# A change to a kernel

A Trainium2 kernel in Tile. Each change is traced through the code before it is run; then its result is given, and at the end why.

## The inputs

From the reference program:

~~~python
D_MODEL = 1024
BATCH = 1
SEQ = 512
DEPTH = 2
N_META = 16
D_ATTN = 512
D_REC = 512
D_MIX = D_ATTN + D_REC
ATTN_HEADS = 4
ATTN_HEAD_DIM = 64
V_HEAD_DIM = 2 * ATTN_HEAD_DIM
ROPE_DIM = ATTN_HEAD_DIM // 4
ROPE_THETA = 500000.0
REC_BLOCKS = 8
REC_BLOCK_DIM = D_REC // REC_BLOCKS
CONV_WIDTH = 4
LRU_C = 8.0
D_FF = -(-8 * D_MODEL // (3 * 256)) * 256
Q_BLOCK = 128
EPS = 1e-6
N_IN = 3 * D_ATTN + 2 * D_REC
CHUNK = 64
QBLOCK = 128
MIX_WIDTH = D_MODEL
HEAD_DIM = 64
CONV_WIDTH_2 = MIX_WIDTH // 4
CONV_K = 3
ATT_WIDTH = (MIX_WIDTH - CONV_WIDTH_2) // 2
DSA_HEADS = ATT_WIDTH // HEAD_DIM
CHK_HEADS = ATT_WIDTH // HEAD_DIM
ROPE_DIM_2 = HEAD_DIM // 4
IDX_HEADS = 8
IDX_DIM = 32
IDX_ROPE_DIM = IDX_DIM // 4
TOPK_MAX = 256
BAND_CHUNKS = 8
REL_CLIP = 128
REL_SIZE = (CHUNK - 1) + REL_CLIP + 1
MEM_LEN = 256
MEM_HEADS = 4
MEM_HEAD_DIM = D_MODEL // MEM_HEADS
D_FF_2 = 4 * D_MODEL
LN_EPS = 1e-5
ALPHA = (2.0 * DEPTH) ** 0.25
BETA = (8.0 * DEPTH) ** -0.25
def setup_inputs(seed=0):
    out = dict(first_inputs(seed))
    for name, value in second_inputs(seed + 1).items():
        if name != "x":
            out[name + "_2"] = value
    return out
def setup_inputs(seed=0):
    import zlib
    import numpy as np
    out = dict(_drawn_inputs(seed))
    spreads = {}
    factors = {'q_norm_g': 3.429, 'k_norm_g': 3.094, 'lambda_q2': 2.729, 'b_rg': 8.0, 'b_ig': 8.0}
    for name, (base, spread) in spreads.items():
        noise = np.random.default_rng([zlib.crc32(name.encode()), seed]).standard_normal(out[name].shape)
        drawn = base * np.exp(spread * noise) if base else spread * noise
        out[name] = __import__('jax').numpy.asarray(drawn.astype(out[name].dtype))
    for name, factor in factors.items():
        out[name] = (out[name] * factor).astype(out[name].dtype)
    return out
~~~

## The kernel

This version passes the check below. Parts that the changes do not touch are left out, as marked.

~~~python
import itertools
import math
from contextlib import ExitStack
import concourse.bass as bass
import concourse.tile as tile
from concourse import mybir
from concourse._compat import with_exitstack
F32 = mybir.dt.float32
F32R = mybir.dt.float32r
BF = mybir.dt.bfloat16
I32 = mybir.dt.int32
AF = mybir.ActivationFunctionType
OP = mybir.AluOpType
AX = mybir.AxisListType
D = 1024
S = 512
NM = 16
T = S + NM
FF1 = 2816
FF2 = 4096
SWAP = [i + 8 if i < 8 else i - 8 if i < 16 else i for i in range(32)]
G_MIX, G_FFN, QG, KG, SUB, CW, CB, BRG, BIG, LRU, RECG, LAM = 0, 8, 16, 17, 18, 19, 35, 39, 43, 47, 51, 55
N_PAR1 = 59
C_ID, C_BLK, C_MASK = 0, 128, 130
C_COS = C_MASK + 240
C_SIN = C_COS + T
C_INV = C_SIN + T
N_CST = C_INV + 4
LN_G, LN_B, CW2 = 0, 24, 48
N_PAR2 = 54
ALPHA = 4.0 ** 0.25
TWO_PI = (6.28125, float.fromhex("0x1.fb4p-10"), 2 * math.pi - 6.28125 - float.fromhex("0x1.fb4p-10"))
SWAP4 = [i + 4 if i < 4 else i - 4 if i < 8 else i for i in range(32)]
RSQRT = (0.7235756368277992, -0.8286977591370136, 0.7162484347877347, -0.6910104446405826)
LOW = -1e30
TAKEN = -3e38
@with_exitstack
def both_blocks(ctx: ExitStack, tc: tile.TileContext, xT, cst, par1, w1in, w1out, w1gu, w1dn, wgate,
                memT, pos, par2, rel, w2in, w2mix, w2mq, w2mkv, w2mo, w2f1, w2f2, out):
    nc = tc.nc
    consts = ctx.enter_context(tc.tile_pool(name="consts", bufs=1))
    wpool = ctx.enter_context(tc.tile_pool(name="w", bufs=1))
    res = ctx.enter_context(tc.tile_pool(name="res", bufs=1))
    psum = ctx.enter_context(tc.tile_pool(name="psum", bufs=1, space=bass.MemoryType.PSUM))
    BANKS = {"mm": 3, "sc": 2, "tr": 1, "av": 1, "bc": 1}
    EXTRA = {"mix1": None, "ff1": None, "mix2": "tr", "cross": "tr", "ff2": None}
    extra, turns = None, {}
    ALL = [(0, 264), (264, 528)]
    REAL = [(16, 528)]
    h = []
    for k in range(8):
        h.append(res.tile([128, T], F32, name=f"h{k}"))
    cs = consts.tile([128, C_COS], F32)
    ct = consts.tile([128, N_CST - C_COS], F32)
    xa = [(res.tile([128, T], F32R, name=f"xh{k}"), res.tile([128, T], F32R, name=f"xl{k}")) for k in range(8)]
    ident = cs[:, C_ID:C_ID + 128]
    blk = cs[:, C_BLK:C_BLK + 2]
    ones = consts.tile([128, 128], F32)
    nc.vector.memset(ones, 1.0 / D)
    one2 = consts.tile([128, 2], F32)
    nc.vector.memset(one2, 1.0)
    ident_b = consts.tile([128, 128], BF)
    mask_b = consts.tile([128, 240], BF)
    cos1, sin1 = ct[:, :T], ct[:, T:2 * T]
    inv = ct[:, 2 * T:]
    def f(ap):
        return ap.bitcast(F32)
    def weight(src, kt=8):
        raw = wpool.tile([128, 8, 128], F32, name="wraw", bufs=3)
        nc.sync.dma_start(raw[:, :kt], src)
        hi = wpool.tile([128, 8, 128], F32R, name="whi", bufs=3)
        nc.scalar.copy(hi[:, :kt], raw[:, :kt])
        lo = wpool.tile([128, 8, 128], F32R, name="wlo", bufs=3)
        nc.vector.tensor_sub(lo[:, :kt], raw[:, :kt], f(hi[:, :kt]))
        return hi, lo
    def mm3(ps, wh, wl, xh, xl, first, last):
        nc.tensor.matmul(ps, wh, xh, start=first, stop=False)
        nc.tensor.matmul(ps, wh, xl, start=False, stop=False)
        nc.tensor.matmul(ps, wl, xh, start=False, stop=last)
    def bank(name):
        n = turns[name] = turns.get(name, 0) + 1
        if name == extra and n % (BANKS[name] + 1) == 0:
            name = "bc"
        return psum.tile([128, 512], F32, name=name, bufs=BANKS[name])
    def share(part):
        nonlocal extra
        extra = EXTRA[part]
    def proj(w, xs, spans):
        got = []
        for a, b in spans:
            ps = bank("mm")
            for k, (xh, xl) in enumerate(xs):
                mm3(ps[:, :b - a], w[0][:, k], w[1][:, k], xh[:, a:b], xl[:, a:b], k == 0, k == len(xs) - 1)
            got.append((ps[:, :b - a], a, b))
        return got
    def split(hi, lo, x):
        nc.scalar.copy(hi, x)
        nc.vector.tensor_sub(lo, x, f(hi))
    def pieces(p, hi, lo, scale):
        nc.scalar.activation(hi, p, AF.Copy, scale=scale)
        nc.vector.scalar_tensor_tensor(lo, p, scale, f(hi), op0=OP.mult, op1=OP.subtract)
    def rsqrt(pool, v, rows, n):
        y = pool.tile([128, 16], F32, name="nwy", bufs=3)
        t = pool.tile([128, 16], F32, name="nwt", bufs=3)
        v, y, t = v[:rows, :n], y[:rows, :n], t[:rows, :n]
        nc.vector.tensor_scalar(y.bitcast(I32), v.bitcast(I32), -0.5, 1597463007.0, op0=OP.mult, op1=OP.add)
        u = pool.tile([128, 16], F32, name="nwu", bufs=3)[:rows, :n]
# ... lines 108 to 115 left out
    def rnorm(pool, xs, a, b, rhs, n, eps):
        c = rhs.shape[1]
        ch = 88 if (b - a) % 88 == 0 else 128
        J = (b - a) // ch
        ps = bank("av")
        for j in range(J):
            for e, x in enumerate(xs):
                nc.tensor.matmul(ps[:ch, 2 * j:2 * j + 2], x[:, a + ch * j:a + ch * j + ch], rhs[:, :2], start=e == 0,
                                 stop=e == len(xs) - 1)
        v = pool.tile([128, 16], F32, name="nwv", bufs=3)
        nc.vector.tensor_scalar(v[:ch, :2 * J], ps[:ch, :2 * J], 1.0 / n, eps, op0=OP.mult, op1=OP.add)
        y = rsqrt(pool, v, ch, 2 * J)
        got = []
        per = J if J * ch <= 512 else J // 2
        if rhs is blk:
            rep = pool.tile([128, 12, 64], F32, name="nrep", bufs=1)
            nc.scalar.copy(rep[:ch, :2 * J], y[:, :, None].to_broadcast([ch, 2 * J, 64]))
        for j0 in range(0, J, per):
            ps = bank("bc")
            for j in range(j0, j0 + per):
                src = rep[:ch, 2 * j:2 * j + 2].rearrange("p a b -> p (a b)") if rhs is blk else \
                    y[:, 2 * j:2 * j + 1].to_broadcast([ch, 128])
                nc.tensor.transpose(ps[:, ch * (j - j0):ch * (j - j0 + 1)], src, ident[:ch, :ch])
            got.append((ps[:, :ch * per], a + ch * j0, a + ch * (j0 + per)))
        return got
    def sumsq(pool, tiles, a, b):
        acc = pool.tile([128, T], F32, name="ss_acc", bufs=1)
        sq = pool.tile([128, T], F32, name="ss_sq", bufs=1)
        for i, t in enumerate(tiles):
            o = sq if i else acc
            nc.gpsimd.tensor_mul(o[:, a:b], t[:, a:b], t[:, a:b])
            if i:
                nc.gpsimd.tensor_add(acc[:, a:b], acc[:, a:b], sq[:, a:b])
        return [acc]
    WOUT = ((0, 1, 2, 3, 4, 5, 6, 7),)
    PAIRS = 3
    TOPK = (1, 2, 3)
    STEPS2 = ('I', 'V', 'i1', 'i2', 'i3', 'Q1', 'Q0', 'K', 'Q2', 'C0', 'd0', 'A00', 'C1', 'A01', 'p', 'A10', 'A11', 'C2', 'v0', 'd2', 'v1', 'p', 'p', 'd3', 'A20', 'd1', 'A21')
    STEPS1 = ("q01", "a0", "q2", "a1", "g01", "q3", "a2", "g2", "a3", "g3")
    QROWS = [(0, 16)] + [(16 + 128 * i, 144 + 128 * i) for i in range(4)]
    KEYS = [128, 256, 384, 512, 528]
    for l in range(2):
        share("mix1")
        lam_init = 0.8 - 0.6 * math.exp(-0.3 * l)
        late = REAL if l == 1 else ALL
        l0 = late[0][0]
        with ExitStack() as lay:
            small = lay.enter_context(tc.tile_pool(name="small", bufs=1))
            par = small.tile([128, N_PAR1], F32)
            nc.sync.dma_start(par, par1[l])
            def col(c):
                return par[:, c:c + 1]
            def prep(gain, a, b):
                for k in range(8):
                    hi, lo = xa[k]
                    nc.scalar.activation(hi[:, a:b], h[k][:, a:b], AF.Copy, scale=col(gain + k))
                    nc.vector.scalar_tensor_tensor(lo[:, a:b], h[k][:, a:b], col(gain + k), f(hi[:, a:b]),
                                                   op0=OP.mult, op1=OP.subtract)
            w0 = None
            if l == 0:
                w0 = weight(w1in[l, 12])
                for k in range(8):
                    nc.sync.dma_start(h[k], xT[k])
                nc.sync.dma_start(cs, cst[:, :C_COS])
                nc.vector.tensor_copy(ident_b, ident)
                nc.vector.tensor_copy(mask_b, cs[:, C_MASK:])
            prep(G_MIX, 0, T)
            if l == 0:
                with tc.tile_pool(name="first", bufs=1) as fp:
                    acc = fp.tile([128, T], F32)
                    for k in range(8):
                        sq = fp.tile([128, T], F32, name="sq", bufs=3)
                        nc.scalar.activation(sq if k else acc, h[k], AF.Square)
                        if k:
                            nc.vector.tensor_add(acc, acc, sq)
                    rows = rnorm(small, [acc], 0, T, one2, D, 1e-6)
            else:
                rows = rnorm(small, sumsq(small, h, 0, T), 0, T, one2, D, 1e-6)
            rbc = small.tile([128, T], F32, name="rbc", bufs=1)
            for p, a, b in rows:
                nc.scalar.copy(rbc[:, a:b], p)
            lt = small.tile([128, 8], F32)
            nc.vector.tensor_mul(lt[:, 0:1], col(LAM), col(LAM + 1))
# ... lines 199 to 205 left out
            gs = small.tile([128, 10], F32)
# ... lines 207 to 209 left out
            lc = small.tile([128, 9, 4], F32)
            L = par[:, LRU:LRU + 4]
# ... lines 212 to 226 left out
            with ExitStack() as mixer:
                actb = mixer.enter_context(tc.tile_pool(name="actb", bufs=1))
                at = mixer.enter_context(tc.tile_pool(name="at", bufs=1))
                with ExitStack() as recs:
                    rec = recs.enter_context(tc.tile_pool(name="rec", bufs=1, side="right"))
                    wg = wpool.tile([128, 8, 128], F32, name="wraw", bufs=3)
                    nc.sync.dma_start(wg, wgate[l])
                    wgh = rec.tile([128, 8, 128], F32R)
                    wgl = rec.tile([128, 8, 128], F32R)
# ... lines 236 to 239 left out
                    for i in range(4):
                        w = weight(w1in[l, 12 + i]) if i or w0 is None else w0
                        xr = rec.tile([128, T + 3], F32, name="xr", bufs=1)
# ... lines 243 to 245 left out
                        xc = rec.tile([128, T], F32, name="xc", bufs=1)
# ... lines 247 to 250 left out
                        xch = rec.tile([128, T], F32R, name="xch", bufs=1)
                        xcl = rec.tile([128, T], F32R, name="xcl", bufs=1)
                        split(xch, xcl, xc)
                        rg = rec.tile([128, T], F32, name="rg", bufs=1)
                        ig = rec.tile([128, T], F32, name="ig", bufs=1)
# ... lines 256 to 263 left out
                        d = rec.tile([128, T], F32, name="d", bufs=1)
# ... lines 265 to 273 left out
                        hh = at.tile([128, T], F32, name=f"hh{i}", bufs=1)
# ... lines 275 to 277 left out
                odd = odds.enter_context(tc.tile_pool(name="odd", bufs=1, side="right"))
                heads, mix = {}, [None] * 8
                def qkv(hd):
                    pool = at if hd % 2 == 0 else odd
                    qs = pool.tile([128, 2, T], F32R, name="qs", bufs=1)
                    k1 = pool.tile([128, 2, T], F32R, name="k1", bufs=1)
                    k2 = pool.tile([128, 2, T], F32R, name="k2", bufs=1)
                    for m, gain, spans in ((4 + hd, col(KG), ALL), (hd, gs[:, 0:1], late)):
                        w = weight(w1in[l, m])
                        raw = at.tile([128, T], F32, name="raw", bufs=3)
                        sq = at.tile([128, T], F32, name="sq", bufs=1)
# ... lines 289 to 298 left out
                        hi = at.tile([128, T], F32R, name="nh", bufs=1)
                        lo = at.tile([128, T], F32R, name="nl", bufs=1)
# ... lines 301 to 310 left out
                    raw = at.tile([128, T], F32, name="raw", bufs=3)
                    for p, a, b in proj(w, xa, ALL):
                        nc.vector.tensor_mul(raw[:, a:b], p, rbc[:, a:b])
                    vh = pool.tile([128, 5, 128], F32R, name="vh", bufs=1)
                    vl = pool.tile([128, 5, 128], F32R, name="vl", bufs=1)
# ... lines 316 to 326 left out
                def attend1(hd):
                    qs, k1, k2, vh, vl = heads[hd]
                    oT = at.tile([128, T], F32, name="oT", bufs=1)
                    sq = at.tile([128, T], F32, name="osq", bufs=1)
                    for grp in range(2):
# ... lines 332 to 334 left out
                        ath = at.tile([128, 5, 272], F32R, name="ath", bufs=1)
                        atl = at.tile([128, 5, 272], F32R, name="atl", bufs=1)
# ... lines 337 to 339 left out
                        for i in tiles:
# ... lines 341 to 345 left out
                            st = at.tile([128, 12], F32, name="st", bufs=3)
                            for c in range(2):
                                p = at.tile([128, T], F32, name="p", bufs=3)
# ... lines 349 to 396 left out
                    hi = actb.tile([128, T], F32R, name=f"bh{hd}")
                    lo = actb.tile([128, T], F32R, name=f"bl{hd}")
                    split(hi[:, l0:], lo[:, l0:], oT[:, l0:])
                    mix[hd] = hi, lo
                def gate(hd):
                    w = weight(w1in[l, 16 + hd])
                    gt = at.tile([128, T], F32, name="raw", bufs=3)
                    for p, a, b in proj(w, xa, late):
                        nc.vector.tensor_mul(gt[:, a:b], p, rbc[:, a:b])
                    nc.scalar.activation(gt[:, l0:], gt[:, l0:], AF.Gelu_apprx_tanh)
                    nc.vector.tensor_mul(hs[hd][:, l0:], hs[hd][:, l0:], gt[:, l0:])
                def recout():
                    rows = rnorm(small, sumsq(small, hs, l0, T), l0, T, one2, 512, 1e-6)
                    t2 = [at.tile([128, 2, T], F32R, name=n, bufs=1) for n in ("qs", "k1", "k2")]
                    t1 = [at.tile([128, 5, 128], F32R, name=n, bufs=1).rearrange("p a b -> p (a b)") for n in ("vh", "vl")]
                    spare = [t[:, e] for t in t2 for e in range(2)] + t1
                    for i in range(4):
                        for p, a, b in rows:
                            nc.vector.scalar_tensor_tensor(hs[i][:, a:b], hs[i][:, a:b], col(RECG + i), p, op0=OP.mult, op1=OP.mult)
                        hi, lo = spare[2 * i], spare[2 * i + 1]
                        split(hi[:, l0:T], lo[:, l0:T], hs[i][:, l0:])
                        mix[4 + i] = hi, lo
                def w_out(ks):
                    for m in range(8):
                        w = weight(w1out[l, m])
                        for a, b in late:
                            ps = bank("mm")
                            for k in ks:
                                mm3(ps[:, :b - a], w[0][:, k], w[1][:, k], mix[k][0][:, a:b], mix[k][1][:, a:b], k == ks[0],
                                    k == ks[-1])
                            nc.vector.tensor_add(h[m][:, a:b], h[m][:, a:b], ps[:, :b - a])
# ... lines 428 to 434 left out
            with ExitStack() as ffn:
                share("ff1")
                ff = ffn.enter_context(tc.tile_pool(name="ff", bufs=1))
                prep(G_FFN, l0, T)
                r2 = small.tile([128, T], F32, name="rbc", bufs=1)
                for p, a, b in rnorm(small, sumsq(small, h, l0, T), l0, T, one2, D, 1e-6):
                    nc.scalar.copy(r2[:, a:b], p)
                f0 = 0
                for nf in (8, 7, 7):
                    ys = []
                    for i in range(nf):
                        wg_ = weight(w1gu[l, 2 * (f0 + i)])
                        sg = ff.tile([128, T], F32, name="sg", bufs=3)
                        for p, a, b in proj(wg_, xa, late):
                            nc.vector.tensor_mul(sg[:, a:b], p, r2[:, a:b])
                        nc.scalar.activation(sg[:, l0:], sg[:, l0:], AF.Silu)
                        wu_ = weight(w1gu[l, 2 * (f0 + i) + 1])
                        su = ff.tile([128, T], F32, name="su", bufs=3)
                        for p, a, b in proj(wu_, xa, late):
                            nc.vector.tensor_mul(su[:, a:b], p, r2[:, a:b])
                        nc.vector.tensor_mul(su[:, l0:], su[:, l0:], sg[:, l0:])
                        hi = ff.tile([128, T], F32R, name=f"yh{i}")
                        lo = ff.tile([128, T], F32R, name=f"yl{i}")
                        split(hi[:, l0:], lo[:, l0:], su[:, l0:])
                        ys.append((hi, lo))
                    for m in range(8):
                        w = weight(w1dn[l, m, :, f0:f0 + nf], nf)
                        for p, a, b in proj(w, ys, late):
                            nc.vector.tensor_add(h[m][:, a:b], h[m][:, a:b], p)
                    f0 += nf
    FULL = [(0, S)]
    HALF = [(0, 256), (256, 512)]
    QT = [(128 * i, 128 * i + 128) for i in range(4)]
    x2 = [(hi[:, :S], lo[:, :S]) for hi, lo in xa]
    def X(k, a, b):
        return h[k][:, NM + a:NM + b]
    def phase(nm, w, xs, evac, head=0, tail=0, after=None):
        def one(ms, spans):
            ws = {}
            for sp in spans:
                for m in ms:
                    if m not in ws:
                        ws[m] = weight(w(m))
                    for p, a, b in proj(ws[m], xs, [sp]):
                        evac(m, p, a, b)
                if after and ms and ms[-1] == nm - 1:
                    after(*sp)
        one(list(range(head)), HALF)
        for m in range(head, nm - tail):
            one([m], FULL)
        one(list(range(nm - tail, nm)), HALF)
    with ExitStack() as blk2:
        sm = blk2.enter_context(tc.tile_pool(name="sm", bufs=1))
        tabs = []
        with tc.tile_pool(name="tab", bufs=1) as tb:
            halfpi = tb.tile([128, 1], F32)
            nc.vector.memset(halfpi, math.pi / 2)
            pi = tb.tile([128, S], I32)
            nc.sync.dma_start(pi, bass.AP(tensor=pos.tensor, offset=pos.offset, ap=[[0, 128], [1, S]]))
            pf = tb.tile([128, S], F32)
            nc.vector.tensor_copy(pf, pi)
            for n in range(2):
                ang = tb.tile([128, S], F32, name="ang")
                tn = tb.tile([128, S], F32, name="tn")
                if n:
                    co = sm.tile([128, S], F32, name="co")
                    si = sm.tile([128, S], F32, name="si")
                else:
                    co, si = cos1[:, :S], sin1[:, :S]
                nc.vector.tensor_scalar(ang, pf, inv[:, 2 * n:2 * n + 1], None, op0=OP.mult)
# ... lines 505 to 512 left out
                nc.scalar.activation(co, ang, AF.Sin, bias=halfpi, scale=-1.0)
                tabs.append((co, si))
        def parts(pool, name, shape=None, **kw):
            return (pool.tile(shape or [128, S], F32R, name=name + "h", **kw),
                    pool.tile(shape or [128, S], F32R, name=name + "l", **kw))
        def rope(p, a, b, tab, swap):
            co, si = tab
            t = sm.tile([128, S], F32, name="rt", bufs=1)
            u = sm.tile([128, S], F32, name="ru", bufs=1)
            nc.vector.stream_shuffle(t[:, a:b], p, swap)
            nc.vector.tensor_mul(u[:, a:b], p, co[:, a:b])
            nc.gpsimd.tensor_mul(t[:, a:b], t[:, a:b], si[:, a:b])
            nc.vector.tensor_add(u[:, a:b], u[:, a:b], t[:, a:b])
            return u[:, a:b]
        class Norm:
            def __init__(self, pool, g, b, xs, store=False):
                self.pool, self.g, self.b, self.xs, self.store = pool, g, b, xs, store
                self.acc = pool.tile([128, S], F32, name="acc")
            def add(self, m, p, a, b, first=True, last=True):
                if first:
                    nc.vector.scalar_tensor_tensor(X(m, a, b), X(m, a, b), ALPHA, p, op0=OP.mult, op1=OP.add)
                else:
                    nc.vector.tensor_add(X(m, a, b), X(m, a, b), p)
                if last:
                    if m == 0:
                        nc.gpsimd.tensor_copy(self.acc[:, a:b], X(m, a, b))
                    else:
                        nc.gpsimd.tensor_add(self.acc[:, a:b], self.acc[:, a:b], X(m, a, b))
            def finish(self, a, b):
# ... lines 542 to 545 left out
                for k in range(8):
                    nc.vector.tensor_sub(X(k, a, b), X(k, a, b), mu)
                    sq = self.pool.tile([128, 256], F32, name=f"nsq{k}")
                    nc.scalar.activation(sq, X(k, a, b), AF.Square)
                    if k % 2 and k < 2 * PAIRS:
                        nc.gpsimd.tensor_add(sq, sq, pairs.pop())
                    pairs.append(sq)
                (rs, _, _), = rnorm(sm, pairs, 0, n, one2, D, 1e-5)
                for k in range(8):
                    bias = par[:, self.b + k:self.b + k + 1]
                    nc.vector.scalar_tensor_tensor(X(k, a, b), X(k, a, b), par[:, self.g + k:self.g + k + 1], rs,
                                                   op0=OP.mult, op1=OP.mult)
                    if self.xs:
                        hi, lo = self.xs[k]
                        nc.scalar.activation(hi[:, a:b], X(k, a, b), AF.Identity, bias=bias)
                        nc.vector.scalar_tensor_tensor(lo[:, a:b], X(k, a, b), bias, f(hi[:, a:b]), op0=OP.add, op1=OP.subtract)
                for k in range(8):
                    nc.scalar.activation(X(k, a, b), X(k, a, b), AF.Identity, bias=par[:, self.b + k:self.b + k + 1])
                    if self.store:
                        nc.sync.dma_start(out[k][:, a:b], X(k, a, b))
        for k in range(8):
            split(x2[k][0], x2[k][1], X(k, 0, S))
        for l in range(2):
            par = sm.tile([128, N_PAR2], F32, name="par2", bufs=2)
            nc.sync.dma_start(par, par2[l])
            share("mix2")
            keep = ExitStack()
            mixp = keep.enter_context(tc.tile_pool(name="mixp", bufs=1, side="right"))
            mixb = parts(mixp, "mb", [128, 6, S])
            mix = [None, None] + [(mixb[0][:, k], mixb[1][:, k]) for k in range(6)]
            with ExitStack() as mixer:
                mx = mixer.enter_context(tc.tile_pool(name="mx", bufs=1))
                dq = mx.tile([128, 6, S], F32R, name="dq")
                dk = parts(mx, "dk")
                dvv = parts(mx, "dvv", [128, 4, 128])
                iw = mx.tile([128, 4, 8], F32, name="iw")
                sc = [mx.tile([128, QT[i][1]], F32, name=f"isc{i}") for i in range(4)]
# ... lines 583 to 585 left out
                idx = idxs.enter_context(tc.tile_pool(name="idx", bufs=1, side="right"))
                iq = idx.tile([128, 8, S], F32R, name="iq")
                ik = idx.tile([128, S], F32R, name="ik")
                nat, chk, ch = {}, {}, None
                def win(m):
                    return w2in[l, m]
                def natural():
                    return parts(mx, "n", bufs=1)
                def transposed(raw, n):
                    ps = bank("tr")
                    for j in range(4):
                        nc.tensor.transpose(ps[:, 128 * j:128 * j + n], raw[:n, QT[j][0]:QT[j][1]], ident[:n, :n])
                    return ps.rearrange("p (j c) -> p j c", j=4)
                def attend(ps, nk, bias, dst):
                    st = mx.tile([128, 4], F32, name="st", bufs=4)
                    p = mx.tile([128, S + 2], F32, name="p", bufs=2)
                    nc.vector.tensor_tensor_reduce(p[:, :nk], ps[:, :nk], bias, scale=-1.0, scalar=3.4e38, op0=OP.add,
                                                   op1=OP.min, accum_out=st[:, 0:1])
                    nc.scalar.activation(p[:, :nk], p[:, :nk], AF.Exp, bias=st[:, 0:1], scale=-1.0, accum_out=st[:, 1:2])
                    nc.vector.reciprocal(st[:, 2:3], st[:, 1:2])
                    nc.scalar.activation(p[:, :nk], p[:, :nk], AF.Copy, scale=st[:, 2:3])
                    turn(p, nk, dst)
                def turn(p, nk, dst):
                    ps = bank("tr")
                    for j in range(nk // 128):
                        nc.tensor.transpose(ps[:, 128 * j:128 * j + 128], p[:, 128 * j:128 * j + 128], ident)
                    split(dst[0], dst[1], ps[:, :nk].rearrange("p (j c) -> p j c", c=128))
                def scores(q, k1, k2, n):
                    ps = bank("sc")
                    n = max(n, 256)
                    nc.tensor.matmul(ps[:, :n], q, k1[:, :n], start=True, stop=False)
                    nc.tensor.matmul(ps[:, :n], q, k2[:, :n], start=False, stop=True)
                    return ps
                def index_in(m, p, a, b):
                    u = rope(p, a, b, tabs[1], SWAP4)
                    if a == 0:
                        nat[m] = natural()
                    hi, lo = nat[m][0][:, a:b], nat[m][1][:, a:b]
                    if m < 2:
                        split(hi, lo, u)
                        for e in range(4):
                            for o, t in ((0, hi), (32, lo), (64, hi), (96, lo)):
                                nc.sync.dma_start(f(iq[o:o + 32, 4 * m + e, a:b]), f(t[32 * e:32 * e + 32]))
                    else:
                        nc.scalar.copy(hi, u)
                        nc.scalar.copy(ik[:64, a:b], u[:64])
                        nc.vector.tensor_sub(ik[64:, a:b], u[64:], f(hi[64:]))
                def I():
                    phase(3, win, x2, index_in)
                def V():
                    w = weight(win(3))
                    raw = sm.tile([128, S], F32, name="rt", bufs=1)
                    for p, a, b in proj(w, x2, FULL):
                        nc.scalar.copy(raw[:72], p[:72])
                    p3 = transposed(raw, 72)
                    for o in (0, 64):
                        split(dvv[0][:, :, o:o + 64], dvv[1][:, :, o:o + 64], p3[:, :, :64])
                    nc.vector.tensor_scalar(iw, p3[:, :, 64:72], 8.0 ** -0.5, None, op0=OP.mult)
                def indexer(i):
                    q0, q1 = QT[i]
                    for hd in range(8):
                        ps = bank("sc")
                        nc.tensor.matmul(ps[:, :q1], iq[:, hd, q0:q1], ik[:, :q1], start=True, stop=True)
                        rl = mx.tile([128, S + 2], F32, name="p", bufs=2)
                        nc.scalar.activation(rl[:, :q1], ps[:, :q1], AF.Relu)
                        if hd:
                            nc.vector.scalar_tensor_tensor(sc[i][:, :q1], rl[:, :q1], iw[:, i, hd:hd + 1], sc[i][:, :q1],
                                                           op0=OP.mult, op1=OP.add)
                        else:
                            nc.vector.tensor_scalar(sc[i][:, :q1], rl[:, :q1], iw[:, i, 0:1], None, op0=OP.mult)
                    nc.gpsimd.memset(sc[i][:64, q1 - 64:q1], LOW)
                def topk(i):
                    n = QT[i][1]
                    for r in range(16):
                        m8 = mx.tile([128, 8], F32, name="m8", bufs=4)
                        nc.vector.max(m8, sc[i][:, :n])
                        nc.vector.match_replace(sc[i][:, :n], m8, sc[i][:, :n], TAKEN)
                        if r % 4 == 3:
                            yield
                    nc.vector.tensor_scalar(sc[i][:, :n], sc[i][:, :n], TAKEN / 2, LOW, op0=OP.is_gt, op1=OP.mult)
                    ready.add(i)
                    yield
                ready = {0}
                bg = itertools.chain(*(topk(i) for i in TOPK))
                def stack(dst, hi, lo):
                    for e in range(2):
                        nc.sync.dma_start(f(dst[e][:64]), f(hi[64 * e:64 * e + 64]))
                        nc.sync.dma_start(f(dst[e][64:]), f(lo[64 * e:64 * e + 64]))
                def K():
                    w = weight(win(4))
                    for p, a, b in proj(w, x2, FULL):
                        split(dk[0], dk[1], rope(p, a, b, tabs[0], SWAP))
                def Q(k):
                    w = weight(win(5 + k))
                    for p, a, b in proj(w, x2, FULL):
                        hi, lo = natural()
                        pieces(rope(p, a, b, tabs[0], SWAP), hi, lo, 0.125)
                        stack([dq[:, 2 * k], dq[:, 2 * k + 1]], hi, lo)
                def dsa(i):
                    while i not in ready:
                        next(bg)
                    q0, q1 = QT[i]
                    for par_ in range(2):
                        r = slice(64 * par_, 64 * par_ + 64)
                        aT = parts(mx, "da", [128, 4, 3, 128])
                        for n in range(3):
                            ps = scores(dq[:, 2 * n + par_, q0:q1], dk[0], dk[1], q1)
                            attend(ps, q1, sc[i][:, :q1], (aT[0][:, :i + 1, n], aT[1][:, :i + 1, n]))
                        ps = bank("av")
                        for j in range(i + 1):
                            mm3(ps[:, :384], dvv[0][:, j], dvv[1][:, j], aT[0][:, j], aT[1][:, j], j == 0, j == i)
                        p3 = ps[r, :384].rearrange("p (n c) -> p n c", n=3)
                        split(mixb[0][r, 0:3, q0:q1], mixb[1][r, 0:3, q0:q1], p3)
                def open_ch():
                    idxs.close()
                    return keep.enter_context(tc.tile_pool(name="ch", bufs=1, side="right"))
                def C(pr):
                    ks = [[ch.tile([128, S], F32R, name=n, bufs=3) for n in ("ck1", "ck2", "cq")] for e in range(2)]
                    w = weight(win(8 + 3 * pr))
                    for p, a, b in proj(w, x2, FULL):
                        hi, lo = natural()
                        split(hi, lo, p)
                        stack([ks[0][0], ks[1][0]], hi, hi)
                        stack([ks[0][1], ks[1][1]], lo, lo)
                    w = weight(win(9 + 3 * pr))
                    for p, a, b in proj(w, x2, FULL):
                        hi, lo = natural()
                        pieces(p, hi, lo, 0.125)
                        stack([ks[0][2], ks[1][2]], hi, lo)
                    w = weight(win(10 + 3 * pr))
                    raw = sm.tile([128, S], F32, name="rt", bufs=1)
                    for p, a, b in proj(w, x2, FULL):
                        nc.scalar.copy(raw, p)
                    cv = parts(mx, "cv", [128, 4, 128], bufs=2)
                    split(cv[0], cv[1], transposed(raw, 128))
                    chk[pr] = ks, cv
                def A(pr, e):
# ... lines 723 to 725 left out
                    bt = mx.tile([128, S], F32, name="bt", bufs=1)
                    nc.sync.dma_start(bt, rel[l, 2 * pr + e])
                    nc.gpsimd.memset(bt[:64, S - 64:], LOW)
                    for g in range(2):
                        aT = parts(mx, "ca", [128, 4, 256], bufs=1)
                        kts = 2 * g + 2
                        for t in aT:
                            nc.gpsimd.memset(f(t[:, kts - 1, 0:128]), 0.0)
                        for z in range(2):
                            i = 2 * g + z
                            q0, q1 = QT[i]
                            ps = scores(q[:, q0:q1], k1, k2, q1)
                            attend(ps, q1, bt[:, S - q1:], [t[:, :i + 1, 128 * z:128 * z + 128] for t in aT])
                            next(bg, None)
                        ps = bank("av")
                        for j in range(kts):
                            mm3(ps[:, :256], cv[0][:, j], cv[1][:, j], aT[0][:, j], aT[1][:, j], j == 0, j == kts - 1)
                        o = slice(256 * g, 256 * g + 256)
                        split(mixb[0][r, 3 + pr, o], mixb[1][r, 3 + pr, o], ps[r, :256])
                def conv(n):
                    u = mx.tile([128, S + 2], F32, name="p", bufs=2)
                    y = sm.tile([128, S], F32, name="rt", bufs=1)
                    nc.gpsimd.memset(u[:, :2], 0.0)
                    w = weight(win(17 + 3 * n))
                    for p, a, b in proj(w, x2, FULL):
                        nc.scalar.copy(u[:, 2:], p)
                    w = weight(win(18 + 3 * n))
                    for p, a, b in proj(w, x2, FULL):
                        nc.vector.tensor_mul(u[:, 2:], u[:, 2:], p)
                    nc.vector.tensor_scalar(y, u[:, 0:S], par[:, CW2 + n:CW2 + n + 1], None, op0=OP.mult)
                    for j in (1, 2):
                        nc.vector.scalar_tensor_tensor(y, u[:, j:j + S], par[:, CW2 + 2 * j + n:CW2 + 2 * j + n + 1], y,
                                                       op0=OP.mult, op1=OP.add)
                    w = weight(win(19 + 3 * n))
                    for p, a, b in proj(w, x2, FULL):
                        nc.vector.tensor_mul(y, y, p)
                    mix[n] = [ch.tile([128, S], F32R, name=t, bufs=3) for t in (("ck1", "ck2") if n else ("cq", "ck2"))]
                    split(mix[n][0], mix[n][1], y)
                run = {"I": I, "V": V, "i": indexer, "K": K, "Q": Q, "d": dsa, "C": C, "A": A, "v": conv,
                       "p": lambda: next(bg, None)}
                for step in STEPS2:
                    if step[0] in "CAv" and ch is None:
                        ch = open_ch()
                    run[step[0]](*(int(c) for c in step[1:]))
            share("cross")
            cross = ExitStack()
            kvp = cross.enter_context(tc.tile_pool(name="kvp", bufs=1))
            mems = ExitStack()
            mp = mems.enter_context(tc.tile_pool(name="mp", bufs=1))
            ln = Norm(mp, LN_G, LN_B, x2)
            phase(8, lambda m: w2mix[l, m], mix, ln.add, tail=3, after=ln.finish)
            mem = [parts(mp, f"mem{k}", [128, 256]) for k in range(8)]
            for k in range(8):
                mr = kvp.tile([128, 256], F32, name="mr", bufs=2)
                nc.sync.dma_start(mr, memT[k])
                split(mem[k][0], mem[k][1], mr)
            mk = [parts(kvp, f"mk{k}", [128, 256]) for k in range(8)]
            mv = parts(kvp, "mv", [128, 2, D])
            for m in range(8):
                w = weight(w2mkv[l, m])
                for p, a, b in proj(w, mem, [(0, 256)]):
                    split(mk[m][0], mk[m][1], p)
            for c in range(4):
                pss = [bank("mm")[:, :256] for _ in range(2)]
                for e in range(2):
                    w = [t.rearrange("p a b -> p (a b)").rearrange("p (a b) -> p a b", b=256) for t in weight(w2mkv[l, 8 + 2 * c + e])]
                    for j, ps in enumerate(pss):
                        for k in range(4):
# ... lines 794 to 796 left out
                for j, ps in enumerate(pss):
                    o = slice(256 * c, 256 * c + 256)
                    split(mv[0][:, j, o], mv[1][:, j, o], ps)
            mems.close()
            keep.close()
            with cross:
                cr = cross.enter_context(tc.tile_pool(name="cr", bufs=1))
                mop = cross.enter_context(tc.tile_pool(name="mop", bufs=1, side="right"))
                mo = [parts(mop, f"mo{k}") for k in range(8)]
                def heads(m, p, a, b):
                    if m % 2 == 0 and a == 0:
                        qs[m] = parts(cr, "mq0", bufs=2)
                        qs[m + 1] = parts(cr, "mq1", bufs=2)
                    pieces(p, qs[m][0][:, a:b], qs[m][1][:, a:b], 1.0 / 16)
                    if m % 2 and b == S:
                        head_(m // 2)
                def head_(hd):
                    aT = parts(cr, "ma", [128, 2, S])
                    for i in range(4):
# ... lines 816 to 820 left out
                        st = cr.tile([128, 4], F32, name="st", bufs=4)
                        p = cr.tile([128, 256], F32, name="p", bufs=3)
# ... lines 823 to 827 left out
                    for e in range(2):
                        ps = bank("av")
                        o = slice(256 * hd + 128 * e, 256 * hd + 128 * e + 128)
                        for j in range(2):
                            mm3(ps, mv[0][:, j, o], mv[1][:, j, o], aT[0][:, j], aT[1][:, j], j == 0, j == 1)
                        split(mo[2 * hd + e][0], mo[2 * hd + e][1], ps)
                qs = {}
                phase(8, lambda m: w2mq[l, m], x2, heads, head=2)
                ln = Norm(mop, LN_G + 8, LN_B + 8, x2)
                phase(8, lambda m: w2mo[l, m], mo, ln.add, tail=3, after=ln.finish)
            with ExitStack() as ffn:
                share("ff2")
                ff = ffn.enter_context(tc.tile_pool(name="ff", bufs=1))
                ln = Norm(ff, LN_G + 16, LN_B + 16, x2 if l == 0 else None, l == 1)
                for part in range(4):
                    ys = [parts(ff, f"y{i}") for i in range(8)]
                    def up(m, p, a, b):
                        r = ff.tile([128, S], F32, name="r", bufs=3)
                        nc.scalar.activation(r[:, a:b], p, AF.Relu)
                        nc.gpsimd.tensor_mul(r[:, a:b], r[:, a:b], r[:, a:b])
                        split(ys[m][0][:, a:b], ys[m][1][:, a:b], r[:, a:b])
# ... lines 849 to 852 left out
def _tiles(w):
    import numpy as np
    L, K, N = w.shape
    return np.ascontiguousarray(w.reshape(L, K // 128, 128, N // 128, 128).transpose(0, 3, 2, 1, 4))
def _values(w):
    import numpy as np
    L, K, N = w.shape
    return np.ascontiguousarray(w.reshape(L, 2, 4, 128, N // 256, 256).transpose(0, 4, 1, 3, 2, 5)).reshape(L, N // 128, 128, 8, 128)
def _cols(v, n):
    L = v.shape[0]
    return v.reshape(L, n, 128).transpose(0, 2, 1)
def _second_in(w):
    import numpy as np
    offs = np.cumsum((0, 256, 256, 256, 384, 64, 64, 256, 32, 8, 384, 384, 384))
    cb, cc, ch, dq, dk, dv, iq, ik, iw, cq, ck, cv = (w[:, :, a:b] for a, b in zip(offs[:-1], offs[1:]))
    got = [iq, ik, ik, ik, ik, dv, iw, np.zeros((2, D, 56), w.dtype), dk, dk, dq]
    for p in range(3):
        got += [t[:, :, 128 * p:128 * p + 128] for t in (ck, cq, cv)]
    for p in range(2):
        got += [t[:, :, 128 * p:128 * p + 128] for t in (cc, ch, cb)]
    return np.concatenate(got, 2)
def kernel(**inputs):
# ... lines 875 to 936 left out
    for name, a in arrays.items():
        args.append(nc.dram_tensor(name, a.shape, mybir.dt.from_np(a.dtype), kind="ExternalInput").ap())
    args.append(nc.dram_tensor("out_0_dram", (8, 128, S), F32, kind="ExternalOutput").ap())
# ... lines 940 to 945 left out
~~~

## The check

Each version is built for the chip and then run in the instruction-level simulator with its race detector on. The run must end, and the outputs must be finite and agree with the reference within bounds. A version can fail by a data race, a semaphore race, a deadlock, NaN or inf, wrong values, a read of memory that it has not written, or a refusal by the build. The simulator fills memory that was never written with NaN and refuses most reads of bytes that still belong to an earlier tile. Tile gives a tile its slot at its first write; tiles of one tag take their slots in the order in which the code first writes them, while other ready work may be reordered; a deadlock over slots is found when the kernel is built. The race detector takes semaphore waits and drains, with what follows from them, as order. Queue order serves between TensorE's matmuls and transposes, except in the row-tile case below; on another engine it does not order a compute instruction's write after an earlier compute instruction's read, whatever the distance. It also counts as data races, when nothing orders them, two engines on one PSUM bank and 32-partition quadrant, reads included; two matmuls from different row tiles of one tiling mode into one bank and quadrant; and two Pool instructions in which different Q7 cores both read or both write the same 16 partitions, the cores being counted from each operand's start partition. A wait on an engine's compute instruction covers its earlier compute instructions. Most reads of SBUF or PSUM bytes last written under another tensor's name are refused, padding included.

## Change 1, to the kernel above

~~~diff
--- before.py
+++ after.py
@@ -148,9 +148,9 @@
                 nc.gpsimd.tensor_add(acc[:, a:b], acc[:, a:b], sq[:, a:b])
         return [acc]
     WOUT = ((0, 1, 2, 3, 4, 5, 6, 7),)
-    PAIRS = 3
+    PAIRS, HEAD = 4, (4, 2, 3)
     TOPK = (1, 2, 3)
-    STEPS2 = ('I', 'V', 'i1', 'i2', 'i3', 'Q1', 'Q0', 'K', 'Q2', 'C0', 'd0', 'A00', 'C1', 'A01', 'p', 'A10', 'A11', 'C2', 'v0', 'd2', 'v1', 'p', 'p', 'd3', 'A20', 'd1', 'A21')
+    STEPS2 = ('H', 'I', 'i1', 'i2', 'i3', 'Q1', 'Q0', 'Q2', 'C0', 'd0', 'A00', 'C1', 'A01', 'p', 'A10', 'A11', 'C2', 'v0', 'd2', 'v1', 'p', 'p', 'd3', 'A20', 'd1', 'A21')
     STEPS1 = ("q01", "a0", "q2", "a1", "g01", "q3", "a2", "g2", "a3", "g3")
     QROWS = [(0, 16)] + [(16 + 128 * i, 144 + 128 * i) for i in range(4)]
     KEYS = [128, 256, 384, 512, 528]
@@ -468,21 +468,21 @@
     x2 = [(hi[:, :S], lo[:, :S]) for hi, lo in xa]
     def X(k, a, b):
         return h[k][:, NM + a:NM + b]
+    def products(ms, spans, w, xs, evac, after=None):
+        ws = {}
+        for sp in spans:
+            for m in ms:
+                if m not in ws:
+                    ws[m] = weight(w(m))
+                for p, a, b in proj(ws[m], xs, [sp]):
+                    evac(m, p, a, b)
+            if after:
+                after(*sp)
     def phase(nm, w, xs, evac, head=0, tail=0, after=None):
-        def one(ms, spans):
-            ws = {}
-            for sp in spans:
-                for m in ms:
-                    if m not in ws:
-                        ws[m] = weight(w(m))
-                    for p, a, b in proj(ws[m], xs, [sp]):
-                        evac(m, p, a, b)
-                if after and ms and ms[-1] == nm - 1:
-                    after(*sp)
-        one(list(range(head)), HALF)
+        products(range(head), HALF, w, xs, evac)
         for m in range(head, nm - tail):
-            one([m], FULL)
-        one(list(range(nm - tail, nm)), HALF)
+            products([m], FULL, w, xs, evac)
+        products(range(nm - tail, nm), HALF, w, xs, evac, after)
     with ExitStack() as blk2:
         sm = blk2.enter_context(tc.tile_pool(name="sm", bufs=1))
         tabs = []
@@ -563,8 +563,9 @@
                     nc.scalar.activation(X(k, a, b), X(k, a, b), AF.Identity, bias=par[:, self.b + k:self.b + k + 1])
                     if self.store:
                         nc.sync.dma_start(out[k][:, a:b], X(k, a, b))
-        for k in range(8):
-            split(x2[k][0], x2[k][1], X(k, 0, S))
+        for a, b in HALF:
+            for k in range(8):
+                split(x2[k][0][:, a:b], x2[k][1][:, a:b], X(k, a, b))
         for l in range(2):
             par = sm.tile([128, N_PAR2], F32, name="par2", bufs=2)
             nc.sync.dma_start(par, par2[l])
@@ -617,30 +618,36 @@
                     nc.tensor.matmul(ps[:, :n], q, k2[:, :n], start=False, stop=True)
                     return ps
                 def index_in(m, p, a, b):
-                    u = rope(p, a, b, tabs[1], SWAP4)
-                    if a == 0:
-                        nat[m] = natural()
-                    hi, lo = nat[m][0][:, a:b], nat[m][1][:, a:b]
-                    if m < 2:
-                        split(hi, lo, u)
-                        for e in range(4):
-                            for o, t in ((0, hi), (32, lo), (64, hi), (96, lo)):
-                                nc.sync.dma_start(f(iq[o:o + 32, 4 * m + e, a:b]), f(t[32 * e:32 * e + 32]))
-                    else:
+                    hi, lo = natural()
+                    split(hi, lo, rope(p, a, b, tabs[1], SWAP4))
+                    for e in range(4):
+                        for o, t in ((0, hi), (32, lo), (64, hi), (96, lo)):
+                            nc.sync.dma_start(f(iq[o:o + 32, 4 * m + e]), f(t[32 * e:32 * e + 32]))
+                def head_in(m, p, a, b):
+                    if m == 2:
+                        u = rope(p, a, b, tabs[1], SWAP4)
+                        if a == 0:
+                            nat[0] = natural()
+                        hi = nat[0][0][:, a:b]
                         nc.scalar.copy(hi, u)
                         nc.scalar.copy(ik[:64, a:b], u[:64])
                         nc.vector.tensor_sub(ik[64:, a:b], u[64:], f(hi[64:]))
+                    elif m == 4:
+                        split(dk[0][:, a:b], dk[1][:, a:b], rope(p, a, b, tabs[0], SWAP))
+                    else:
+                        if a == 0:
+                            nat[1] = mx.tile([128, S], F32, name="vi")
+                        raw = nat[1]
+                        nc.scalar.copy(raw[:72, a:b], p[:72])
+                        if b == S:
+                            p3 = transposed(raw, 72)
+                            for o in (0, 64):
+                                split(dvv[0][:, :, o:o + 64], dvv[1][:, :, o:o + 64], p3[:, :, :64])
+                            nc.vector.tensor_scalar(iw, p3[:, :, 64:72], 8.0 ** -0.5, None, op0=OP.mult)
+                def H():
+                    products(HEAD, HALF, win, x2, head_in)
                 def I():
-                    phase(3, win, x2, index_in)
-                def V():
-                    w = weight(win(3))
-                    raw = sm.tile([128, S], F32, name="rt", bufs=1)
-                    for p, a, b in proj(w, x2, FULL):
-                        nc.scalar.copy(raw[:72], p[:72])
-                    p3 = transposed(raw, 72)
-                    for o in (0, 64):
-                        split(dvv[0][:, :, o:o + 64], dvv[1][:, :, o:o + 64], p3[:, :, :64])
-                    nc.vector.tensor_scalar(iw, p3[:, :, 64:72], 8.0 ** -0.5, None, op0=OP.mult)
+                    products((0, 1), FULL, win, x2, index_in)
                 def indexer(i):
                     q0, q1 = QT[i]
                     for hd in range(8):
@@ -671,10 +678,6 @@
                     for e in range(2):
                         nc.sync.dma_start(f(dst[e][:64]), f(hi[64 * e:64 * e + 64]))
                         nc.sync.dma_start(f(dst[e][64:]), f(lo[64 * e:64 * e + 64]))
-                def K():
-                    w = weight(win(4))
-                    for p, a, b in proj(w, x2, FULL):
-                        split(dk[0], dk[1], rope(p, a, b, tabs[0], SWAP))
                 def Q(k):
                     w = weight(win(5 + k))
                     for p, a, b in proj(w, x2, FULL):
@@ -761,7 +764,7 @@
                         nc.vector.tensor_mul(y, y, p)
                     mix[n] = [ch.tile([128, S], F32R, name=t, bufs=3) for t in (("ck1", "ck2") if n else ("cq", "ck2"))]
                     split(mix[n][0], mix[n][1], y)
-                run = {"I": I, "V": V, "i": indexer, "K": K, "Q": Q, "d": dsa, "C": C, "A": A, "v": conv,
+                run = {"H": H, "I": I, "i": indexer, "Q": Q, "d": dsa, "C": C, "A": A, "v": conv,
                        "p": lambda: next(bg, None)}
                 for step in STEPS2:
                     if step[0] in "CAv" and ch is None:
@@ -773,7 +776,7 @@
             mems = ExitStack()
             mp = mems.enter_context(tc.tile_pool(name="mp", bufs=1))
             ln = Norm(mp, LN_G, LN_B, x2)
-            phase(8, lambda m: w2mix[l, m], mix, ln.add, tail=3, after=ln.finish)
+            phase(8, lambda m: w2mix[l, m], mix, ln.add, tail=2, after=ln.finish)
             mem = [parts(mp, f"mem{k}", [128, 256]) for k in range(8)]
             for k in range(8):
                 mr = kvp.tile([128, 256], F32, name="mr", bufs=2)
~~~

### Trace

1. Hunks in order.
 - Constants: `PAIRS, HEAD = 4, (4, 2, 3)`. `STEPS2` gains 'H' in front and loses 'V' and 'K'.
 - `products` replaces the inner `one` of `phase`. It uses tags wraw, whi, wlo (3 slots each) and bank "mm".
 - The initial split of `x2` goes by halves of 256 columns.
 - `index_in` handles m = 0, 1 in one full span. `head_in` handles m = 4, 2, 3 in halves, with a new tile "vi" in pool `mx`. It writes `ik`, `dk`, `dvv`, `iw`.
 - `V` and `K` are removed and `run` changes.
 - The `w2mix` phase has tail 2 instead of 3.

2. `PAIRS`: does the list of squares still cover all eight tiles? The condition is `if k % 2 and k < 2 * PAIRS`, now k < 8. At k=0 the list is [sq0]. At k=1, sq0 is popped, added into sq1, and sq1 is appended. At k=7, sq6 is popped and added into sq7. Four entries remain, where there were five before (three sums plus sq6 and sq7). `rnorm` starts with e == 0 and stops at `len(xs) - 1`, so 4 works as 5 did. The new Pool add reads the distinct tiles nsq6 and nsq7, each fully written by ScalarE, in SBUF. The setup of `pairs` is in left-out lines of finish. The sum is the same.

3. `products`: can holding weights deadlock? `ws` for HEAD holds m=4, 2, 3: three whi and three wlo tiles against bufs=3. First half: weights 4, 2, 3 are loaded. Second half: the same three are read and none is loaded. In `I`, weight(0) needs the slot of weight 4, whose last reader is the second-half matmul for m=4, and that depends on no later weight. No cycle arises here. Tail 2 holds only two weights.

4. `after` in `phase`: old code required `ms` to be nonempty and its last entry to be nm - 1. New code calls `after` per span of the last `products` call, even with an empty range. The printed callers pass after with tail=2 (m = 6, 7) and tail=3 (m = 5, 6, 7). The `w2mq` phase has tail 0 and after None. For w2mix: m = 0..5 run FULL, then 6, 7 on (0,256) and finish(0,256), then 6, 7 on (256,512) and finish(256,512). Each half of every X(k) and of `acc` is complete before its finish. The w2f2 call is in left-out lines and nothing is assumed about it.

5. The split of `x2` by halves: for (0,256), k = 0..7, then (256,512). Both halves write hi and lo on all 128 partitions before `proj` reads `xh[:, a:b]` for the same half. Together they cover columns 0..511, so `I` at FULL also reads written bytes.

6. `head_in`, m=2: `nat[0] = natural()` at a=0. The hi tile takes the one slot "nh", is written for [0,256) and later for [256,512). Its lo tile is never written, so it takes no slot and is never read. Between the two visits come m=3 at a=0 and m=4 at a=256. Neither calls `natural`, so nothing in between needs "nh". `I` at m=0 then calls `natural()`, which can start once the read `f(hi[64:])` of the second half is done. `ik[:64, a:b]` and `ik[64:, a:b]` are both written in both halves. For `nc.vector.tensor_sub(ik[64:, a:b], u[64:], f(hi[64:]))` the two SBUF inputs both start at partition 64, the same quadrant.

7. `rope` in halves: "rt" and "ru" have one slot each. Order: m=4 half 0, m=2 half 0, m=4 half 1, m=2 half 1. Each use writes [a:b] and reads [a:b], then ends. Would a raw tile for m=3 on "rt" have stayed open across the m=4 rope? The change uses a separate tile instead: `nat[1] = mx.tile([128, S], F32, name="vi")`. That keeps "rt" free for the m=4 rope but adds bytes, taken up in step 10.

8. m=3: at a=0, `raw[:72, 0:256]`. At a=256, `raw[:72, 256:512]`, then `transposed(raw, 72)`. It reads raw[:72] in four blocks of 128 columns, all written. The PSUM view is [128,4,128] and columns 0:64 and 64:72 of each block are read, all written. `iw` and `dvv` get full writes. m=4 fills `dk` in two halves before `d0` reads it. PSUM users remain "mm", "tr" and the substitute "bc", with the banks already reserved.

9. `index_in`: one full span per m. `iq[o:o+32, 4*m+e]` and `t[32*e:32*e+32]` are both [32, 512]. m=0 fills heads 0..3 and m=1 heads 4..7, with o = 0, 32, 64, 96 covering all partitions. `natural()` per call: m=1 needs m=0's hi and lo after their DMAs have read them, and those DMAs wait on nothing later. `indexer` reads `iq` and `ik` afterwards.

10. Space, in bytes per partition while `idx` (or `ch`) is open beside `mx`.
 - consts: 1480 + 4240 + 512 + 8 + 256 + 480 = 6976.
 - w: 9 × 4096 = 36864.
 - res: 24 × 2112 = 50688.
 - sm: co, si, rt, ru 8192, par2 432, nwy/nwt/nwu/nwv 768; 9392.
 - mixp: 2 × 12288 = 24576.
 - mx before: dq 12288, dk 4096, dvv 4096, iw 128, isc 5120, st 64, p 4112, n 4096, m8 128, da 12288, cv 8192, bt 2048, ca 8192; 64848.
 - idx: 16384 + 2048 = 18432. ch: 3 tags × 3 × 2048 = 18432, the same.
 Sum before: 6976 + 36864 + 50688 + 9392 + 24576 + 64848 + 18432 = 211776.

11. The limit: the Trainium skill's SBUF page gives 224 KiB active on trn2 less 16 KiB of descriptor scratch, about 208 KiB usable, taken here as roughly 212992. The old version leaves 1216 bytes. "vi" is a new tag in `mx` with one slot of 512 × 4 = 2048 bytes. New sum: 213824, which is 832 over. Does anything shrink? `V` and `K` lose only a use of "rt" and "ru", which `rope` and `C` still need. "n" keeps both slots for `index_in`, `Q` and `C`. No tag in `mx` or `sm` disappears.

12. Could the sum be too high? Tags of one pool placed without `offset=` do not share slots, and `mx` stays open through all of `STEPS2`. `sm` opens outside `mx`, so its tags are held throughout. Rounding tiles up only raises the total, and the left-out lines can only add. The one open point is the scratch size, which the left-out part of kernel might set. With the stated 16 KiB the tiles do not fit.

13. Weighing: the data flow of the new steps closes on slots, halves and banks (steps 2 to 9). The space count exceeds the stated limit by 832 bytes on every schedule, and it is met when the build places the pools, before any run. The forecast is a refusal for lack of SBUF space. The remaining doubt is the exact limit and the unseen w2f2 call.

Verdict before the run: the build refuses it (chance of passing: 27 in 100).

### Result

The version was refused by the build.

~~~text
ValueError: Not enough space for pool "idx" with 18 kb per partition, max_allocated=0 in MemoryType.SB. There was 16.84375 kb per partition left
  Pool allocated at kernel.py:587
  line 944, in kernel: both_blocks(tc, *args)
~~~

## Trying a fix

Steps 10 to 12 found this: "vi" adds 2048 bytes to `mx`. The message confirms it: "idx" needs 18 kb, 16.84375 kb remain, 1184 bytes short against the 832 counted. The raw tile must reuse a tag; "p" is idle during `H`, unlike "rt".

~~~diff
--- before.py
+++ after.py
@@ -637,5 +637,5 @@
                     else:
                         if a == 0:
-                            nat[1] = mx.tile([128, S], F32, name="vi")
+                            nat[1] = mx.tile([128, S + 2], F32, name="p", bufs=2)
                         raw = nat[1]
                         nc.scalar.copy(raw[:72, a:b], p[:72])
~~~

Dropping "vi" returns 2 kb, so 18.84375 kb should remain for the 18 kb of "idx" and of `ch`. Between the two visits of m=3, `head_in` opens no other "p", and `indexer` uses that tag only after `H`, so no slot cycle arises. Only written columns and rows are transposed. The remaining risk lies in faults that the refusal hid, such as the held weights or the unseen call with w2f2. Chance of passing: 88 in 100.

The patched version passed the check.

The run confirms that the pools fit and that taking the raw tile from "p" breaks no slot order; it ran in the simulator, not on a chip. The patch cures the fault by removing the extra 2048 bytes, and the whole change stays. It gives up some freedom of order: one of the two "p" slots stays with the raw tile until its transposes end, so the second `rl` of `indexer` has to wait for them.

## Why change 1 failed

A tag keeps its slots for as long as its pool is open, and tiles of one tag share them; both are rules of the language. A new tag in `mx` is therefore charged through all of `STEPS2`, although its last read comes in `H`, and the refusal falls on the pool opened later that no longer fits, here "idx". Before the change the raw tile of `V` borrowed "rt", which `sm` held anyway.

On a chip. The build refuses this version, so no program exists and nothing reaches a chip.

The trace in hindsight. The forecast was right, by the true cause, and step 11 decided it. Its figures are off by 352 bytes: "The old version leaves 1216 bytes" should be 864, and "which is 832 over" should be 1184, repeated in step 13 as "832 bytes". Padding each tile to 32 bytes accounts for 192 of the 352 (`cs` 24, `ct` 16, `one2` 24, "par2" 16, "p" 48, "st" 64); the other 160 are not visible in the printed lines. The sums 211776 of step 10 and 213824 of step 11 are low by at least those 192 bytes. Step 12 had said that rounding and left-out lines can only raise the total, which held. The result settles that the pools do not fit; the message does not print the limit itself, so part of the 160 may lie there. The w2f2 call, left open in step 4, was not touched by the repair, and the patched version passed with it.

To carry over. When a change gives a short-lived tile a new tag in a long-lived pool while SBUF is nearly full, add up the padded bytes of all pools open together, the one opened last included; look also for an existing tag with slots large enough, one of which can be held until the tile's last read without a cycle of waits.
